# A change to a kernel

A Trainium2 kernel in raw Bass for eight cores. Each change is traced through the code before it is run; then its result is given, and at the end why.

## The inputs

From the reference program:

~~~python
D_MODEL = 1024
BATCH = 1
SEQ = 16384
DEPTH = 1
DEC_BATCH = 8
DEC_SEQ = 32
PAST_LEN = 4096
CHUNK = 64
MIX_WIDTH = D_MODEL
CONV_WIDTH = MIX_WIDTH // 2
CONV_HEADS = 8
CONV_K = 3
CONV_HIST = CONV_K - 1
POOL_WIDTH = MIX_WIDTH - CONV_WIDTH
POOL_WINDOWS = (2, 4, 8, 16)
POOL_GROUPS = len(POOL_WINDOWS)
POOL_GROUP = POOL_WIDTH // POOL_GROUPS
POOL_HIST = max(POOL_WINDOWS) - 1
IN_COLS = 3 * CONV_WIDTH + POOL_WIDTH
D_FF = 4 * D_MODEL
PLE_DIM = 256
EPS = 1e-6
kernel_name = "hybrid_conv_pool_streaming_encoder_step"
def setup_inputs(seed: int = 0) -> dict:
    key = jax.random.key(seed)
    ks = jax.random.split(key, 24)
    f32 = jnp.float32
    nrm = lambda k, s, sc: jax.random.normal(k, s, f32) * sc
    gain = lambda k, s: 1.0 + 0.05 * jax.random.normal(k, s, f32)
    return {
        "x_prompt": nrm(ks[0], (BATCH, SEQ, D_MODEL), 1.0),
        "x_sample": nrm(ks[1], (DEC_BATCH, DEC_SEQ, D_MODEL), 1.0),
        "state_conv": nrm(ks[2], (DEPTH, DEC_BATCH, CONV_HIST, CONV_WIDTH), 1.0),
        "state_pool": nrm(ks[3], (DEPTH, DEC_BATCH, POOL_HIST, POOL_WIDTH), 1.0),
        "p_prompt": nrm(ks[4], (DEPTH, BATCH, SEQ, PLE_DIM), 1.0),
        "p_sample": nrm(ks[5], (DEPTH, DEC_BATCH, DEC_SEQ, PLE_DIM), 1.0),
        "g_mix": gain(ks[6], (DEPTH, D_MODEL)),
        "w_in": nrm(ks[7], (DEPTH, D_MODEL, IN_COLS), D_MODEL ** -0.5),
        "w_conv": nrm(ks[8], (DEPTH, CONV_K, CONV_WIDTH), CONV_K ** -0.5),
        "w_pool": nrm(ks[9], (DEPTH, POOL_GROUPS, POOL_GROUP, POOL_GROUP), POOL_GROUP ** -0.5),
        "pool_scale": gain(ks[10], (DEPTH, POOL_WIDTH)),
        "w_out": nrm(ks[11], (DEPTH, MIX_WIDTH, D_MODEL), MIX_WIDTH ** -0.5),
        "g_mlp": gain(ks[12], (DEPTH, D_MODEL)),
        "w_up": nrm(ks[13], (DEPTH, D_MODEL, D_FF), D_MODEL ** -0.5),
        "w_down": nrm(ks[14], (DEPTH, D_FF, D_MODEL), D_FF ** -0.5),
        "g_ple": gain(ks[15], (DEPTH, D_MODEL)),
        "w_ple": nrm(ks[16], (DEPTH, PLE_DIM, D_MODEL), PLE_DIM ** -0.5),
        "w_ple_gate": nrm(ks[17], (DEPTH, D_MODEL, D_MODEL), D_MODEL ** -0.5),
        "g_final": gain(ks[18], (D_MODEL,)),
    }
~~~

## The kernel

This version passes the check below. Parts that the changes do not touch are left out, as marked.

~~~python
import numpy as np
import concourse.bass as bass
import concourse.mybir as mybir
from concourse.bass_utils import run_bass_kernel_spmd
F32 = mybir.dt.float32
BF16 = mybir.dt.bfloat16
AF = mybir.ActivationFunctionType
ALU = mybir.AluOpType
NCORES = 8
D = 1024
KD = 8
NPT = 2048
NSAMP = 32
NTOK = NPT + NSAMP
NHALO = 16
NT = 5
TN = NTOK // NT
TW0 = TN + NHALO
LASTP = TN - NSAMP
DFF = 4096
NB = 8
FB = DFF // NB
EPS = 1e-6
WINDOWS = (2, 4, 8, 16)
ARENA_BYTES = 212736
ZORDER = [("u", 0), ("u", 1), ("u", 2), ("u", 3), ("v", 0), ("v", 1), ("c", 0), ("c", 1), ("b", 0), ("b", 1),
          ("v", 2), ("v", 3), ("c", 2), ("c", 3), ("b", 2), ("b", 3)]
ZBASE = {"b": 0, "c": 512, "v": 1024, "u": 1536}
CHUNK_COLS = tuple(ZBASE[kind] + 128 * c for kind, c in ZORDER[::2])
CHUNK_OF = {zc: (i // 2, i % 2) for i, zc in enumerate(ZORDER)}
NCST = 16 + 64 + 68 + 32
# ... lines 32 to 34 left out
class Prog:
    ENGS = ("pe", "act", "dve", "pool", "sp")
    def __init__(self, nc):
        self.nc = nc
        self.nodes = []
        self.wr = {}
        self.rd = {}
        self.where = {}
        self.near = {}
        self._cms = []
        self.esem = {e: self._new_sem("s_" + e) for e in ("pe", "act", "dve", "pool")}
    def _new_sem(self, name):
        cm = self.nc.semaphore(name)
        h = cm.__enter__()
        self._cms.append(cm)
        return h
    def close(self):
        for cm in reversed(self._cms):
            cm.__exit__(None, None, None)
    def place(self, key, off, nbytes):
        lo, hi = off, off + nbytes
        mine = []
        for k, (a, b) in self.where.items():
            if a < hi and lo < b:
                mine.append(k)
                self.near[k].append(key)
        assert key not in self.where, key
        self.where[key] = (lo, hi)
        self.near[key] = mine
    def _note(self, engs, fns, cost, reads, writes):
        n = Node()
        n.i, n.engs, n.fns, n.cost = len(self.nodes), engs, fns, cost
        n.preds, n.succs, n.dma, n.flight, n.sem, n.table, n.store = set(), [], False, 0.0, None, None, False
# ... lines 68 to 82 left out
        return n
    def op(self, engs, fns, cost, reads=(), writes=(), table=None):
        if not isinstance(engs, tuple):
            engs = (engs,)
        if not isinstance(fns, (list, tuple)):
            fns = [fns]
        n = self._note(engs, list(fns), cost if isinstance(cost, tuple) else (cost,) * len(engs), reads, writes)
        n.table = table
        return n
    def dma(self, queue, fn, kb, reads=(), writes=(), store=False, after=()):
        n = self._note((queue,), [fn], (0.7,), reads, writes)
        n.preds.update(after)
        n.dma, n.flight, n.store = True, kb / 330.0, store
        n.sem = self._new_sem("d%d" % n.i)
        return n
    def schedule(self):
        nodes = self.nodes
        for n in nodes:
            n.preds = sorted(n.preds, key=lambda m: m.i)
            for m in n.preds:
                m.succs.append(n)
        at, t = {}, 10.0
        for n in nodes:
            if n.engs == ("pe",):
                t += n.cost[0]
                at[n.i] = t
        self.landing = {}
        for _ in range(5):
            self._pass(at, t)
            at = {n.i: self.est[n.i][1] for n in nodes if n.engs == ("pe",)}
            t = max(at.values())
            self._wires()
    def _wires(self):
# ... lines 116 to 120 left out
        while queue:
# ... lines 122 to 125 left out
            for q in active:
                left[q] -= dt / len(active)
                if left[q] < 1e-6:
# ... lines 129 to 132 left out
                    else:
                        del queue[q]
    def _pass(self, at, t):
        nodes = self.nodes
        for n in reversed(nodes):
# ... lines 138 to 149 left out
        place = {q: 0 for q in fixed}
# ... lines 151 to 157 left out
        wire, table = 0.0, None
# ... lines 159 to 208 left out
    def emit(self, block):
# ... lines 210 to 217 left out
        def run(e):
            def body(h):
                seen = {}
                for n in self.order[e]:
# ... lines 222 to 233 left out
                    for f in n.fns:
                        last = f(h)
                    last.then_inc(n.sem, 16 if n.dma else 1)
                if e == "sp":
                    for n in self.nodes:
# ... lines 239 to 246 left out
class Bump:
    def __init__(self, base, limit):
        self.p = base
        self.limit = limit
    def take(self, nbytes):
        nbytes = (nbytes + 63) // 64 * 64
        o = self.p
        self.p += nbytes
        assert self.p <= self.limit, ("SBUF arena overflow", self.p, self.limit)
        return o
def c_act(n):
    return 0.12 + 0.00094 * n
def c_dve(n):
    return 0.15 + 0.00105 * n
def c_acts(n):
    return 0.20 + 0.00097 * n
def c_dves(n):
    return 0.20 + 0.0014 * n
def c_dve2(n):
    return 0.15 + 0.0014 * n
def c_pool(n):
    return 0.12 + 0.0022 * n
def c_pools(n):
    return 0.10 + 0.00105 * n
def c_pe(n):
    return 0.0025 + n / 2400.0
def build_program(debug=False):
    nc = bass.Bass("TRN2", target_bir_lowering=False)
    def din(name, shape):
        return nc.dram_tensor(name, list(shape), F32, kind="ExternalInput").ap()
    def dout(name, shape):
        return nc.dram_tensor(name, list(shape), F32, kind="ExternalOutput").ap()
# ... lines 279 to 284 left out
    w_pool = din("w_pool", (128, 512))
    yt = dout("yt", (NT, 128, KD * TN))
    st_p = dout("st_p", (128, 68)); st_s = dout("st_s", (128, 68))
    arena_cm = nc.sbuf_tensor("arena", [128, ARENA_BYTES // 4], F32)
    arena = arena_cm.__enter__()
    ps_cms = [nc.psum_tensor("ps%d" % i, [128, 512], F32) for i in range(8)]
    PS = [cm.__enter__() for cm in ps_cms]
    pg = Prog(nc)
    def vf32(off, n):
        return arena[:, off // 4: off // 4 + n]
    def vbf(off, n):
        return arena[:, off // 4: off // 4 + n // 2].bitcast(BF16)
    ACCB = 6
    bankrot, kept = [0], {ACCB, ACCB + 1}
    def nextbank():
        while bankrot[0] % 8 in kept:
            bankrot[0] += 1
        b = bankrot[0] % 8
        bankrot[0] += 1
        return b
    per = Bump(0, ARENA_BYTES)
    W = [TW0] + [TN] * (NT - 1)
    X = []
    for t in range(NT):
        o = per.take(KD * W[t] * 4)
        X.append(vf32(o, KD * W[t]).rearrange("p (k n) -> p k n", k=KD))
        for k in range(KD):
            pg.place(("x", t, k), o + k * W[t] * 4, W[t] * 4)
    HBUF, H_o = [], []
    for i in range(3):
        H_o.append(per.take(KD * TW0 * 2))
    o = per.take(NCST * 4); cst = vf32(o, NCST); pg.place(("cst",), o, NCST * 4)
    ccol = cst[:, 0:16]
    invc = cst[:, 16:80].rearrange("p (g n) -> p g n", g=4)
    sthist = cst[:, 80:148].rearrange("p (c n) -> p c n", c=4)
    gcol = cst[:, 148:180].rearrange("p (g k) -> p g k", g=4)
    o = per.take(512); ones = vf32(o, 128); pg.place(("ones",), o, 512)
    o = per.take(64); epsb = vf32(o, 16); pg.place(("epsb",), o, 64)
    o = per.take(KD * TW0 * 4); SQA = vf32(o, KD * TW0)
    SQ = SQA.rearrange("p (k n) -> p k n", k=KD)
    for q in range(4):
        pg.place(("sq", 0, q), o + q * 2 * TW0 * 4, 2 * TW0 * 4)
    for k in range(KD):
        pg.place(("sqk", k), o + k * TW0 * 4, TW0 * 4)
    RT = []
    for i in range(4):
        o = per.take(TW0 * 4); RT.append(vf32(o, TW0)); pg.place(("rt", i), o, TW0 * 4)
    RM = []
    for t in range(NT):
        o = per.take(TN * 4); RM.append(vf32(o, TN)); pg.place(("rm", t), o, TN * 4)
    wout_o = per.take(16384)
    wout = vbf(wout_o, 8192).rearrange("p (h k n) -> p h k n", h=2, k=KD)
    for h in range(2):
        pg.place(("wout", h), wout_o + h * 8192, 8192)
    win_o = per.take(32768)
    win = vbf(win_o, 16384).rearrange("p (h k n) -> p h k n", h=8, k=KD)
    for h in range(8):
        pg.place(("win", h), win_o + h * 4096, 4096)
    R0 = per.p
    r = Bump(R0, ARENA_BYTES)
    MIX = []
    mix_o = r.p
    for w in range(2):
        o = r.take(KD * TN * 2)
        MIX.append(vbf(o, KD * TN).rearrange("p (k n) -> p k n", k=KD))
        for k in range(KD):
            pg.place(("mix", w, k), o + k * TN * 2, TN * 2)
    o = r.take(1024); wpl = vbf(o, 512).rearrange("p (g n) -> p g n", g=4); pg.place(("wpl",), o, 1024)
    class Ctx:
        pass
    def make_ctx(tag, n):
# ... lines 356 to 359 left out
        def piece(name, k, size, dt=4):
            o = c.off[name] = r.take(k * size * dt)
            for i in range(k):
                pg.place((name, tag, i), o + i * size * dt, size * dt)
            v = vf32(o, k * size) if dt == 4 else vbf(o, k * size)
            return v.rearrange("p (k n) -> p k n", k=k)
        c.U = piece("U", 4, n + 15)
# ... lines 367 to 369 left out
        c.S = piece("S", 2, n + 15)
        c.dT = piece("dT", 4, n, 2)
        c.so = vf32(so_o, 68).rearrange("p (c n) -> p c n", c=4); pg.place(("so", tag), so_o, 272)
        return c
    so_o = r.take(68 * 4)
    CP = make_ctx("p", TN)
    CS = make_ctx("s", NSAMP)
    up_o = [win_o, win_o + 16384]
    UPB = [vbf(q, 4096).rearrange("p (k n) -> p k n", k=KD) for q in up_o]
    DNB = [vbf(q + 8192, 4096).rearrange("p (k n) -> p k n", k=4) for q in up_o]
# ... lines 380 to 382 left out
    wgate = vbf(wout_o, 8192).rearrange("p (k n) -> p k n", k=KD); pg.place(("wgate",), wout_o, 16384)
    FT, TMP = [], []
    NFT, NTMP = 4, 6
# ... lines 386 to 401 left out
    PT = []
    for s in range(2):
        o = q.take(2 * TN * 2); PT.append(vbf(o, 2 * TN).rearrange("p (k n) -> p k n", k=2)); pg.place(("pT", s), o, 2 * TN * 2)
    HA = (0, 1, 0, 1, 0)
    HB = (2, 1, 0, 3, 4)
    def xs(t, k, full=False):
        return X[t][:, k, :] if full or t else X[0][:, k, NHALO:TW0]
    def hs(t, k):
        return HBUF[HB[t]][:, k, 0:TN]
    rtrot = [0]
    class Norm:
        def __init__(self, t, stage):
            self.t, self.g, self.full = t, stage, stage == 0
            self.n = W[t] if self.full else TN
        def xg(self):
            t, g, n = self.t, self.g, self.n
            i = (HA if self.full else HB)[t]
            for k in range(KD):
                pg.op("act", lambda e, k=k: e.activation(out=HBUF[i][:, k, 0:n], in_=xs(t, k, self.full), func=AF.Copy,
                                                         scale=gcol[:, g, k:k + 1]),
                      c_acts(n), reads=[("x", t, k), ("cst",)], writes=[("H", i, k)])
        def slot(self):
            if self.g == 1:
                return RM[self.t], ("rm", self.t)
            i = rtrot[0] % 4
            rtrot[0] += 1
            return RT[i][:, 0:self.n], ("rt", i)
        def first(self):
            n = self.n
            self.rt, self.rk = self.slot()
            for q in range(4):
                key, k = ("sq", 0, q), 2 * q
                def square(e, k=k):
                    if e is nc.vector:
                        return e.tensor_tensor(out=SQ[:, k:k + 2, 0:n], in0=X[0][:, k:k + 2, :], in1=X[0][:, k:k + 2, :], op=ALU.mult)
                    return e.activation(out=SQ[:, k:k + 2, 0:n], in_=X[0][:, k:k + 2, :], func=AF.Square)
                pg.op(("act", "dve"), square, (c_act(2 * n), c_dves(2 * n)), reads=[("x", 0, k), ("x", 0, k + 1)], writes=[key])
                pg.op("dve", lambda e, k=k: e.tensor_tensor(out=SQ[:, k, 0:n], in0=SQ[:, k, 0:n], in1=SQ[:, k + 1, 0:n], op=ALU.add),
                      c_dves(n), reads=[key], writes=[key])
        def quarter(self, b, q):
            n = self.n
            pg.op("pe", lambda e: e.matmul(PS[b][:, 0:n], lhsT=ones, rhs=SQ[:, 2 * q, 0:n], start=(q == 0), stop=(q == 3)), 4 * c_pe(n),
                  reads=[("ones",), ("sq", 0, q)], writes=[("ps", b)])
        def pre(self):
            t, n = self.t, self.n
            self.rt, self.rk = self.slot()
            self.src, self.sk = self.rt, self.rk
            adders = "pool" if self.full else ("pool", "dve")
            cost = lambda m: c_pool(m) if self.full else (c_pool(m), c_dves(m))
            xv = X[t] if self.full or t else X[0][:, :, NHALO:TW0]
            for h in range(2):
                base, keys = 4 * h * TW0, [("sq", 0, 2 * h), ("sq", 0, 2 * h + 1)]
                pg.op("act", lambda e, h=h, base=base: e.activation(out=SQA[:, base:base + 4 * n].rearrange("p (k n) -> p k n", k=4),
                                                                    in_=xv[:, 4 * h:4 * h + 4, :], func=AF.Square),
                      c_act(4 * n), reads=[("x", t, 4 * h + i) for i in range(4)], writes=keys)
                for m in (2 * n, n):
                    pg.op(adders, lambda e, m=m, base=base: e.tensor_tensor(out=SQA[:, base:base + m], in0=SQA[:, base:base + m],
                                                                            in1=SQA[:, base + m:base + 2 * m], op=ALU.add),
                          cost(m), reads=keys, writes=keys)
            pg.op(adders, lambda e: e.tensor_tensor(out=self.rt, in0=SQA[:, 0:n], in1=SQA[:, 4 * TW0:4 * TW0 + n], op=ALU.add),
                  cost(n), reads=[("sq", 0, q) for q in range(4)], writes=[self.rk])
        def late(self, last=True):
            top = 3 if last else 5
            t, n, b = self.t, self.n, nextbank()
            rt, rk = self.rt, self.rk = self.slot()
            ri = rk[1]
            at = lambda k: SQA[:, k * TW0:k * TW0 + n]
            for k in range(KD):
                def square(e, k=k):
                    if e is nc.scalar:
                        return e.activation(out=at(k), in_=xs(t, k), func=AF.Square)
                    return e.tensor_tensor(out=at(k), in0=xs(t, k), in1=xs(t, k), op=ALU.mult)
                pg.op(("act", "dve", "pool"), square, (c_act(n), c_dves(n), c_pool(n)), reads=[("x", t, k)], writes=[("sqk", k)])
                if 1 <= k <= top:
                    pg.op("dve", lambda e, k=k: e.tensor_tensor(out=at(0), in0=at(0), in1=at(k), op=ALU.add), c_dves(n),
                          reads=[("sqk", 0), ("sqk", k)], writes=[("sqk", 0)])
            ks = (0,) + tuple(range(top + 1, KD))
            for i, k in enumerate(ks):
                pg.op("pe", lambda e, i=i, k=k: e.matmul(PS[b][:, 0:n], lhsT=ones, rhs=at(k), start=(i == 0), stop=(i == len(ks) - 1)), 4 * c_pe(n),
                      reads=[("ones",), ("sqk", k)], writes=[("ps", b)])
            pg.op("act", lambda e: e.activation(out=rt[:, 0:1], in_=epsb[:, 0:1], func=AF.Sqrt), 0.2,
                  reads=[("tmp", i) for i in range(NTMP)], writes=[rk], table="sqrt")
            self.root(b, 1 if last else 2)
            if not last:
                pg.op("act", lambda e: e.activation(out=RT[(ri + 1) % 4][:, 0:1], in_=epsb[:, 0:1], func=AF.Sigmoid), 0.2,
                      reads=[("ps", b)], writes=[("rt", (ri + 1) % 4)], table="sigmoid")
        def root(self, b, parts):
            n, rt, rk = self.n, self.rt, self.rk
            pg.op("act", lambda e: e.activation(out=rt, in_=PS[b][:, 0:n], func=AF.Sqrt, bias=epsb[:, 0:1], scale=1.0 / D),
                  c_acts(n), reads=[("ps", b), ("epsb",)], writes=[rk], table="sqrt")
            q = (n + parts - 1) // parts
            for a in range(0, n, q):
                pg.op("dve", lambda e, a=a: e.reciprocal(out=rt[:, a:min(a + q, n)], in_=rt[:, a:min(a + q, n)]), 0.06 + 0.0065 * q,
                      reads=[rk], writes=[rk])
        def S(self):
            n, b = self.n, nextbank()
            pg.op("pe", lambda e: e.matmul(PS[b][:, 0:n], lhsT=ones, rhs=self.src, start=True, stop=True), 4 * c_pe(n),
                  reads=[("ones",), self.sk], writes=[("ps", b)])
            self.end(b)
        def end(self, b):
            n, rt, rk = self.n, self.rt, self.rk
            self.root(b, 4)
            if self.full:
                r2, r2k = self.r2, self.r2k = self.slot()
                pg.op("act", lambda e: e.activation(out=r2, in_=rt, func=AF.Square), c_act(n), reads=[rk], writes=[r2k])
        def y(self, shared=()):
            t, g, n = self.t, self.g, self.n
            for k in range(KD):
                if k in shared:
                    pg.op("act", lambda e, k=k: e.activation(out=xs(t, k), in_=xs(t, k), func=AF.Copy, scale=gcol[:, g, k:k + 1]),
                          c_acts(n), reads=[("x", t, k), ("cst",)], writes=[("x", t, k)])
                    pg.op("pool", lambda e, k=k: e.tensor_tensor(out=xs(t, k), in0=xs(t, k), in1=self.rt, op=ALU.mult),
                          c_pool(n), reads=[("x", t, k), self.rk], writes=[("x", t, k)])
                else:
                    pg.op("dve", lambda e, k=k: e.scalar_tensor_tensor(out=xs(t, k), in0=xs(t, k), scalar=gcol[:, g, k:k + 1],
                                                                       in1=self.rt, op0=ALU.mult, op1=ALU.mult),
                          c_dve2(n), reads=[("x", t, k), self.rk, ("cst",)], writes=[("x", t, k)])
                if k % 2 == 1:
                    src = X[t][:, k - 1:k + 1, NHALO:TW0] if t == 0 else X[t][:, k - 1:k + 1, :]
                    pg.dma("sp", lambda e, k=k, src=src: e.dma_start(
                        out=yt[t][:, (k - 1) * TN:(k + 1) * TN].rearrange("p (k n) -> p k n", k=2), in_=src), 2 * TN / 2.0,
                        reads=[("x", t, k - 1), ("x", t, k)], store=True)
    def segs(t):
        if t == 0:
            return [(CP, 0, TN, NHALO)]
        if t < NT - 1:
            return [(CP, 0, TN, 0)]
        return [(CP, 0, LASTP, 0), (CS, LASTP, NSAMP, 0)]
    def zmm(t, kind, c, split=False):
        b, (ch, half), zn, hi = nextbank(), CHUNK_OF[(kind, c)], W[t], HA[t]
        fns = [lambda e, k=k: e.matmul(PS[b][:, 0:zn], lhsT=win[:, ch, k, half * 128:half * 128 + 128], rhs=HBUF[hi][:, k, 0:zn],
                                       start=(k == 0), stop=(k == 7)) for k in range(KD)]
        if split:
            for k in range(KD):
                pg.op("pe", fns[k], c_pe(zn), reads=[("win", ch), ("H", hi, k)], writes=[("ps", b)])
        else:
            pg.op("pe", fns, KD * c_pe(zn), reads=[("win", ch)] + [("H", hi, k) for k in range(KD)], writes=[("ps", b)])
        return b
    def zev(t, kind, c, b):
        for seg in segs(t):
            zevac(t, kind, c, b, c % 2, N1[t], *seg)
        if t < NT - 1 and kind in ("u", "c"):
            name, buf, n = ("U", CP.U, 15) if kind == "u" else ("hcv", CP.hcv, 2)
            pg.op("act", lambda e: e.copy(out=buf[:, c, 0:n], in_=buf[:, c, TN:TN + n]), 0.22,
                  reads=[(name, "p", c)], writes=[(name, "p", c)])
    def zevac(t, kind, c, b, slot, N, C, p0, n, hist):
        T = C.tag
        mo = 0 if C is CP else LASTP
        z0 = p0 + hist
        if kind == "u":
# ... lines 552 to 598 left out
    def pmgroup(t, c):
        b = nextbank()
        ss = segs(t)
        pg.op("pe", [lambda e, C=C, n=n, mo=(0 if C is CP else LASTP): e.matmul(PS[b][:, mo:mo + n], lhsT=wpl[:, c, :], rhs=C.dT[:, c, 0:n],
                                                                               start=True, stop=True) for C, _, n, _ in ss],
              c_pe(TN), reads=[("wpl",)] + [("dT", C.tag, c) for C, _, _, _ in ss], writes=[("ps", b)])
        pg.op("act", lambda e: e.activation(out=MIX[t % 2][:, 4 + c, :], in_=PS[b][:, 0:TN], func=AF.Copy, scale=ccol[:, 12 + c:13 + c]),
              c_act(TN), reads=[("ps", b), ("cst",)], writes=[("mix", t % 2, 4 + c)])
    def addback(t, d, b):
        pg.op("dve", lambda e: e.tensor_tensor(out=xs(t, d), in0=xs(t, d), in1=PS[b][:, 0:TN], op=ALU.add), c_dve(TN),
              reads=[("ps", b), ("x", t, d)], writes=[("x", t, d)])
    def ogroup(t, d):
        b = nextbank()
        order = (4, 5, 6, 7, 0, 1, 2, 3)
        pg.op("pe", [lambda e, k=k, ki=ki: e.matmul(PS[b][:, 0:TN], lhsT=wout[:, d // 4, k, (d % 4) * 128:(d % 4) * 128 + 128],
                                                    rhs=MIX[t % 2][:, k, :], start=(ki == 0), stop=(ki == 7))
                     for ki, k in enumerate(order)], KD * c_pe(TN),
              reads=[("mix", t % 2, k) for k in range(KD)] + [("wout", d // 4)], writes=[("ps", b)])
        addback(t, d, b)
    def state_out(C, n, dst):
        T = C.tag
        pg.op("dve", lambda e: e.tensor_copy(out=C.so[:, :, 0:2], in_=C.hcv[:, :, n:n + 2]), 0.1,
              reads=[("hcv", T, c) for c in range(4)], writes=[("so", T)])
        pg.op("dve", lambda e: e.tensor_copy(out=C.so[:, :, 2:17], in_=C.U[:, :, n:n + 15]), 0.15,
              reads=[("U", T, c) for c in range(4)] + [("so", T)], writes=[("so", T)])
        pg.dma("sp", lambda e: e.dma_start(out=dst.rearrange("p (c n) -> p c n", c=4), in_=C.so), 34, reads=[("so", T)], store=True)
    def load_up(j):
        pg.dma("pool", lambda e: e.dma_start(out=UPB[j % 2], in_=w_up[j % NB].rearrange("p (k n) -> p k n", k=KD)), 2048, writes=[("up", j % 2)])
    def load_dn(j):
        pg.dma("pool", lambda e: e.dma_start(out=DNB[j % 2], in_=w_down[j % NB].rearrange("p (k n) -> p k n", k=4)), 2048, writes=[("dn", j % 2)])
    rrot = [0]
    def ugroup(j, t, w, c):
        b, rs, hi = nextbank(), rrot[0] % NTMP, HB[t]
        rrot[0] += 1
        pg.op("pe", [lambda e, k=k: e.matmul(PS[b][:, 0:TN], lhsT=UPB[j % 2][:, k, c * 128:(c + 1) * 128], rhs=hs(t, k),
                                             start=(k == 0), stop=(k == 7)) for k in range(KD)], KD * c_pe(TN),
              reads=[("up", j % 2)] + [("H", hi, k) for k in range(KD)], writes=[("ps", b)])
        pg.op("dve", lambda e: e.scalar_tensor_tensor(out=TMP[rs], in0=PS[b][:, 0:TN], scalar=0.0, in1=RM[t], op0=ALU.max, op1=ALU.mult),
              c_dve(TN), reads=[("ps", b), ("rm", t)], writes=[("tmp", rs)])
        pg.op("act", lambda e: e.activation(out=FT[w % NFT][:, c, :], in_=TMP[rs], func=AF.Square), c_act(TN),
              reads=[("tmp", rs)], writes=[("fT", w % NFT, c)])
    def dgroup(jw, t, d):
        b = nextbank()
        prs = [(j, w, k) for j, w in jw for k in range(4)]
        pg.op("pe", [lambda e, i=i, j=j, w=w, k=k: e.matmul(PS[b][:, 0:TN], lhsT=DNB[j % 2][:, k, d * 128:(d + 1) * 128],
                                                            rhs=FT[w % NFT][:, k, :], start=(i == 0), stop=(i == len(prs) - 1))
                     for i, (j, w, k) in enumerate(prs)], len(prs) * c_pe(TN),
              reads=[("fT", w % NFT, k) for _, w, k in prs] + [("dn", j % 2) for j, _ in jw], writes=[("ps", b)])
        addback(t, d, b)
    def cple(t, d):
        bp = nextbank()
        pg.op("pe", [lambda e, k=k: e.matmul(PS[bp][:, 0:TN], lhsT=wple[:, k, d * 128:(d + 1) * 128], rhs=PT[t % 2][:, k, :],
                                             start=(k == 0), stop=(k == 1)) for k in range(2)], 2 * c_pe(TN),
              reads=[("pT", t % 2), ("wple",)], writes=[("ps", bp)])
        return bp
    def cgate(t, d):
        hi, bg = HB[t], nextbank()
        pg.op("pe", [lambda e, k=k: e.matmul(PS[bg][:, 0:TN], lhsT=wgate[:, k, d * 128:(d + 1) * 128], rhs=hs(t, k),
                                             start=(k == 0), stop=(k == 7)) for k in range(KD)], KD * c_pe(TN),
              reads=[("H", hi, k) for k in range(KD)] + [("wgate",)], writes=[("ps", bg)])
        return bg
    def cmm(t, d):
        return cple(t, d), cgate(t, d)
    def cev(t, d, banks):
        (bp, bg), qs, N = banks, rrot[0] % NTMP, N3[t]
        rrot[0] += 1
        pg.op("dve", lambda e: e.tensor_tensor(out=TMP[qs], in0=PS[bg][:, 0:TN], in1=N.rt, op=ALU.mult), c_dve(TN),
              reads=[("ps", bg), N.rk], writes=[("tmp", qs)])
        pg.op("act", lambda e: e.activation(out=TMP[qs], in_=TMP[qs], func=AF.Sigmoid), c_act(TN),
              reads=[("tmp", qs)], writes=[("tmp", qs)], table="sigmoid")
        pg.op("dve", lambda e: e.tensor_tensor(out=TMP[qs], in0=PS[bp][:, 0:TN], in1=TMP[qs], op=ALU.mult), c_dve(TN),
              reads=[("ps", bp), ("tmp", qs)], writes=[("tmp", qs)])
        pg.op(("pool", "dve"), lambda e: e.tensor_tensor(out=xs(t, d), in0=xs(t, d), in1=TMP[qs], op=ALU.add), (c_pool(TN), c_dves(TN)),
              reads=[("tmp", qs), ("x", t, d)], writes=[("x", t, d)])
    def loadp(t):
        pg.dma("pool", lambda e: e.dma_start(out=PT[t % 2], in_=ppt[t].rearrange("p (k n) -> p k n", k=2)), 416,
               writes=[("pT", t % 2)])
    N1 = [Norm(t, 0) for t in range(NT)]
    N2 = [Norm(t, 1) for t in range(NT)]
    N3 = [Norm(t, 2) for t in range(NT)]
    NL = [Norm(t, 3) for t in range(NT)]
    def loadwin(h, after=()):
        return pg.dma("pool", lambda e: e.dma_start(out=win[:, h, :, :], in_=w_in[h].rearrange("p (k n) -> p k n", k=KD)), 1024,
                      writes=[("win", h)], after=after)
    def loadx(t, after):
        return [pg.dma("sp", lambda e, hf=hf: e.dma_start(out=X[t][:, 4 * hf:4 * hf + 4, :],
                                                          in_=xt[t - 1][:, 4 * hf * TN:(4 * hf + 4) * TN].rearrange("p (k n) -> p k n", k=4)),
                       4 * TN / 2.0, writes=[("x", t, 4 * hf + i) for i in range(4)], after=after) for hf in range(2)]
    pg.dma("sp", lambda e: e.dma_start(out=cst, in_=cstd), 90, writes=[("cst",)])
    wq = [loadwin(0)]
    for q in range(4):
        pg.dma("sp", lambda e, q=q: e.dma_start(out=X[0][:, 2 * q:2 * q + 2, :],
                                                in_=xt0[:, 2 * q * TW0:(2 * q + 2) * TW0].rearrange("p (k n) -> p k n", k=2)),
               1.6 * TW0, writes=[("x", 0, 2 * q), ("x", 0, 2 * q + 1)])
    pg.op("dve", lambda e: e.memset(epsb, EPS), 0.1, writes=[("epsb",)])
    pg.op("dve", lambda e: e.memset(ones, 1.0), 0.1, writes=[("ones",)])
    pg.op("act", lambda e: e.activation(out=RT[3][:, 0:1], in_=epsb[:, 0:1], func=AF.Sqrt), 0.2, reads=[("epsb",)],
          writes=[("rt", 3)], table="sqrt")
    for h in range(1, 8):
        wq.append(loadwin(h))
    pg.dma("pool", lambda e: e.dma_start(out=wpl, in_=w_pool.rearrange("p (g n) -> p g n", g=4)), 128, writes=[("wpl",)])
    wo = [pg.dma("pool", lambda e, h=h: e.dma_start(out=wout[:, h, :, :], in_=w_out[h].rearrange("p (k n) -> p k n", k=KD)), 2048,
                 writes=[("wout", h)]) for h in range(2)]
    x1 = loadx(1, [wq[1]])
    loadx(4, loadx(3, loadx(2, [wo[0]])))
    pg.op("dve", lambda e: e.tensor_copy(out=CS.hcv[:, :, 0:2], in_=sthist[:, :, 0:2]), 0.1, reads=[("cst",)],
          writes=[("hcv", "s", c) for c in range(4)])
    pg.op("dve", lambda e: e.tensor_copy(out=CS.U[:, :, 0:15], in_=sthist[:, :, 2:17]), 0.1, reads=[("cst",)],
          writes=[("U", "s", c) for c in range(4)])
    def zhold(t, lo, hi):
        held = []
        for i in range(lo, hi):
            kind, c = ZORDER[i]
            b = zmm(t, kind, c, split=(t == 0 and i == 0))
            held.append((kind, c, b))
            kept.add(b)
        return held
    def zflush(t, held):
        for kind, c, b in held:
            if t > 0 and kind == "u":
                pmgroup(t - 1, c)
            kept.discard(b)
            zev(t, kind, c, b)
    def zrun(t, lo, hi):
        for i in range(lo, hi):
            zflush(t, zhold(t, i, i + 1))
# ... lines 725 to 745 left out
    sb = nextbank()
# ... lines 747 to 749 left out
    held = zhold(0, 0, 1)
# ... lines 751 to 759 left out
    held = zhold(1, 0, 2)
# ... lines 761 to 768 left out
    L = NT - 1
# ... lines 770 to 775 left out
    def up(j, t):
        w = fw[0]
        fw[0] += 1
        for c in range(4):
            ugroup(j, t, w, c)
        return (j, w)
    def down(jw, t, mid=()):
        mid = dict(mid)
        for d in range(KD):
            dgroup(jw, t, d)
            for st in mid.get(d, ()):
                st()
    def gate(t, d):
        cev(t, d, cmm(t, d))
    N2[2].xg()
    N2[2].pre()
    a0 = up(0, 0)
    for c in range(4):
# ... lines 794 to 796 left out
    for d in range(KD):
        ogroup(L, d)
    down([a0], 0)
    pg.dma("pool", lambda e: e.dma_start(out=wgate, in_=w_gate.rearrange("p (k n) -> p k n", k=KD)), 4096, writes=[("wgate",)])
    pg.dma("pool", lambda e: e.dma_start(out=wple, in_=w_ple.rearrange("p (k n) -> p k n", k=2)), 1024, writes=[("wple",)])
    loadp(0)
    loadp(1)
# ... lines 804 to 806 left out
    N2[4].xg()
    N2[3].pre()
    down([a1], 1)
    N2[3].S()
    prev = (a2, 2)
    runs = [(j, (0, 1, 2)) for j in range(1, NB)] + [(j, (3, 4)) for j in range(3)] + [(j, (3,)) for j in range(3, NB)]
    runs += [(j, (4,)) for j in range(NB - 1, 2, -1)]
    steps = [(r, j, t) for r, (j, ts) in enumerate(runs) for t in ts]
    A = next(i for i, (r, j, t) in enumerate(steps) if t == 3)
    def after(r):
        j = 0 if r < 0 else runs[r][0]
        for k, _ in runs[r + 1:]:
            if k % 2 == j % 2:
                return None if k == j else k
        return None
    mids = {}
    def at(i, d, f):
        mids.setdefault(i, {}).setdefault(d, []).append(f)
    for g in range(3):
        i = A + 4 * g
        at(i, 7, N3[g].S)
        for d in range(KD):
            at(i + 1 + d // 4, 2 * (d % 4) + 1, lambda g=g, d=d: gate(g, d))
        at(i + 3, 7, NL[g].S)
    i = A + 12
    at(i, 4, N3[3].S)
    for d, (k, w) in enumerate(((0, 5), (0, 7), (1, 1), (1, 3), (1, 5), (1, 7), (2, 1), (2, 3))):
        at(i + k, w, lambda d=d: gate(3, d))
    at(i + 2, 3, NL[3].pre)
    at(i + 3, 3, NL[3].S)
    for i, (r, j, t) in enumerate(steps):
        a = up(j, t)
        if (i + 1 == len(steps) or steps[i + 1][0] != r) and after(r) is not None:
            load_up(after(r))
        if i == 1:
            N2[4].pre()
        if i == 3:
            N2[4].S()
        q = i - A
        g, ph = q // 4, q % 4
        if 0 <= q:
            if ph == 0:
                if 0 < g < 4:
                    NL[g - 1].y(range(KD))
                    if g + 1 < NT:
                        loadp(g + 1)
                if g < 3:
                    N3[g].xg()
                    N3[g].pre()
            elif ph == 3 and g < 3:
                NL[g].pre()
        down([prev[0]], prev[1], mids.get(i, {}))
        if i == A + 15:
            NL[3].y(range(KD))
        if i == 0 or steps[i - 1][0] != r:
            if after(r - 1) is not None:
                load_dn(after(r - 1))
        if i == A + 11:
            N3[3].xg()
            N3[3].pre()
        prev = (a, t)
    down([prev[0]], prev[1])
    N3[4].xg()
    held = []
    for d in range(6):
        held.append(cgate(4, d))
        kept.add(held[d])
    N3[4].late(last=False)
    for d in range(KD):
        bp = cple(4, d)
        if d >= 6:
            held.append(cgate(4, d))
        cev(4, d, (bp, held[d]))
        kept.discard(held[d])
    NL[4].late()
    NL[4].y((1, 4, 7))
    pg.schedule()
    if debug:
        return pg
    with nc.Block() as block:
        pg.emit(block)
    pg.close()
    for cm in reversed(ps_cms):
        cm.__exit__(None, None, None)
    arena_cm.__exit__(None, None, None)
    return nc
def _cst(core, w_conv, pool_scale, sconv, spool, gains):
    out = np.empty((128, NCST), np.float32)
    out[:, 0:12] = w_conv.reshape(12, 128).T
    out[:, 12:16] = pool_scale.reshape(4, 128).T
    for g, w in enumerate(WINDOWS):
        cnt = np.minimum(np.arange(16) + 1, w) if core == 0 else np.full(16, w)
        out[:, 16 + 16 * g:32 + 16 * g] = (1.0 / cnt.astype(np.float32))[None, :]
    hist = np.concatenate([sconv, spool], axis=0).reshape(17, 4, 128)
    out[:, 80:148] = hist.transpose(2, 1, 0).reshape(128, 68)
    out[:, 148:180] = np.stack(gains).reshape(32, 128).T
    return out
def _rows(w, k):
    return np.ascontiguousarray(w.reshape(k, 128, -1).transpose(1, 0, 2).reshape(128, -1))
def kernel(x_prompt, x_sample, state_conv, state_pool, p_prompt, p_sample, g_mix, w_in, w_conv,
# ... lines 907 to 921 left out
    for c in range(NCORES):
# ... lines 923 to 925 left out
        m["xt0"] = _rows(np.concatenate([halo, tok[:TN]], axis=0).T, KD)
        m["xt"] = np.stack([_rows(tok[t * TN:(t + 1) * TN].T, KD) for t in range(1, NT)])
        pt = np.concatenate([ppr[c * NPT:(c + 1) * NPT], psmp[c]], axis=0)
        m["ppt"] = np.stack([_rows(pt[t * TN:(t + 1) * TN].T, 2) for t in range(NT)])
# ... lines 930 to 937 left out
    def state(a):
        return np.ascontiguousarray(a.reshape(128, 4, 17).transpose(2, 1, 0).reshape(17, 512))
    last = state(rs[NCORES - 1]["st_p"])
# ... lines 941 to 944 left out
~~~

## The check

Each version is built for the chip and then run in the instruction-level simulator with its race detector on. The run must end, and the outputs must be finite and agree with the reference within bounds. A version can fail by a data race, a semaphore race, a deadlock, NaN or inf, wrong values, a read of memory that it has not written, or a refusal by the build. The simulator fills memory that was never written with NaN and refuses most reads of bytes that still belong to an earlier tile.

## Change 1, to the kernel above

~~~diff
--- before.py
+++ after.py
@@ -326,9 +326,9 @@
         pg.place(("sq", 0, q), o + q * 2 * TW0 * 4, 2 * TW0 * 4)
     for k in range(KD):
         pg.place(("sqk", k), o + k * TW0 * 4, TW0 * 4)
-    RT = []
+    RT, RT_o = [], []
     for i in range(4):
-        o = per.take(TW0 * 4); RT.append(vf32(o, TW0)); pg.place(("rt", i), o, TW0 * 4)
+        o = per.take(TW0 * 4); RT.append(vf32(o, TW0)); pg.place(("rt", i), o, TW0 * 4); RT_o.append(o)
     RM = []
     for t in range(NT):
         o = per.take(TN * 4); RM.append(vf32(o, TN)); pg.place(("rm", t), o, TN * 4)
@@ -460,31 +460,37 @@
                           cost(m), reads=keys, writes=keys)
             pg.op(adders, lambda e: e.tensor_tensor(out=self.rt, in0=SQA[:, 0:n], in1=SQA[:, 4 * TW0:4 * TW0 + n], op=ALU.add),
                   cost(n), reads=[("sq", 0, q) for q in range(4)], writes=[self.rk])
-        def late(self, last=True):
-            top = 3 if last else 5
+        def late(self):
+            top = 5
             t, n, b = self.t, self.n, nextbank()
             rt, rk = self.rt, self.rk = self.slot()
             ri = rk[1]
-            at = lambda k: SQA[:, k * TW0:k * TW0 + n]
             for k in range(KD):
-                def square(e, k=k):
-                    if e is nc.scalar:
-                        return e.activation(out=at(k), in_=xs(t, k), func=AF.Square)
-                    return e.tensor_tensor(out=at(k), in0=xs(t, k), in1=xs(t, k), op=ALU.mult)
-                pg.op(("act", "dve", "pool"), square, (c_act(n), c_dves(n), c_pool(n)), reads=[("x", t, k)], writes=[("sqk", k)])
+                self.square(k, ("act", "dve", "pool"))
                 if 1 <= k <= top:
-                    pg.op("dve", lambda e, k=k: e.tensor_tensor(out=at(0), in0=at(0), in1=at(k), op=ALU.add), c_dves(n),
-                          reads=[("sqk", 0), ("sqk", k)], writes=[("sqk", 0)])
+                    pg.op(("dve", "pool"), lambda e, k=k: e.tensor_tensor(out=self.at(0), in0=self.at(0), in1=self.at(k), op=ALU.add),
+                          (c_dves(n), c_pool(n)), reads=[("sqk", 0), ("sqk", k)], writes=[("sqk", 0)])
             ks = (0,) + tuple(range(top + 1, KD))
             for i, k in enumerate(ks):
-                pg.op("pe", lambda e, i=i, k=k: e.matmul(PS[b][:, 0:n], lhsT=ones, rhs=at(k), start=(i == 0), stop=(i == len(ks) - 1)), 4 * c_pe(n),
-                      reads=[("ones",), ("sqk", k)], writes=[("ps", b)])
+                self.onesum(b, k, i == 0, i == len(ks) - 1)
             pg.op("act", lambda e: e.activation(out=rt[:, 0:1], in_=epsb[:, 0:1], func=AF.Sqrt), 0.2,
                   reads=[("tmp", i) for i in range(NTMP)], writes=[rk], table="sqrt")
-            self.root(b, 1 if last else 2)
-            if not last:
-                pg.op("act", lambda e: e.activation(out=RT[(ri + 1) % 4][:, 0:1], in_=epsb[:, 0:1], func=AF.Sigmoid), 0.2,
-                      reads=[("ps", b)], writes=[("rt", (ri + 1) % 4)], table="sigmoid")
+            self.root(b, 2)
+            pg.op("act", lambda e: e.activation(out=RT[(ri + 1) % 4][:, 0:1], in_=epsb[:, 0:1], func=AF.Sigmoid), 0.2,
+                  reads=[("ps", b)], writes=[("rt", (ri + 1) % 4)], table="sigmoid")
+        def at(self, k):
+            return SQA[:, k * TW0:k * TW0 + self.n]
+        def square(self, k, engs):
+            t, n = self.t, self.n
+            cost = {"act": c_act(n), "dve": c_dves(n), "pool": c_pool(n)}
+            def square(e):
+                if e is nc.scalar:
+                    return e.activation(out=self.at(k), in_=xs(t, k), func=AF.Square)
+                return e.tensor_tensor(out=self.at(k), in0=xs(t, k), in1=xs(t, k), op=ALU.mult)
+            pg.op(engs, square, tuple(cost[e] for e in engs), reads=[("x", t, k)], writes=[("sqk", k)])
+        def onesum(self, b, k, start, stop):
+            pg.op("pe", lambda e: e.matmul(PS[b][:, 0:self.n], lhsT=ones, rhs=self.at(k), start=start, stop=stop), 4 * c_pe(self.n),
+                  reads=[("ones",), ("sqk", k)], writes=[("ps", b)])
         def root(self, b, parts):
             n, rt, rk = self.n, self.rt, self.rk
             pg.op("act", lambda e: e.activation(out=rt, in_=PS[b][:, 0:n], func=AF.Sqrt, bias=epsb[:, 0:1], scale=1.0 / D),
@@ -504,6 +510,37 @@
             if self.full:
                 r2, r2k = self.r2, self.r2k = self.slot()
                 pg.op("act", lambda e: e.activation(out=r2, in_=rt, func=AF.Square), c_act(n), reads=[rk], writes=[r2k])
+        def finish(self, b, pooled):
+            t, g, n = self.t, self.g, self.n
+            rt, rk = self.slot()
+            pg.op("act", lambda e: e.activation(out=rt[:, 0:1], in_=epsb[:, 0:1], func=AF.Sqrt), 0.2,
+                  reads=[("tmp", i) for i in range(NTMP)], writes=[rk], table="sqrt")
+            for k in pooled:
+                pg.op("act", lambda e, k=k: e.activation(out=xs(t, k), in_=xs(t, k), func=AF.Copy, scale=gcol[:, g, k:k + 1]),
+                      c_acts(n), reads=[("x", t, k), ("sqk", k), ("cst",)], writes=[("x", t, k)])
+            pg.op("act", lambda e: e.activation(out=rt, in_=PS[b][:, 0:n], func=AF.Sqrt, bias=epsb[:, 0:1], scale=1.0 / D),
+                  c_acts(n), reads=[("ps", b), ("epsb",)], writes=[rk], table="sqrt")
+            cut = (0, 3 * n // 4, n)
+            for i in range(2):
+                lo, hi = cut[i], cut[i + 1]
+                pg.place(("end", i), RT_o[rk[1]] + lo * 4, (hi - lo) * 4)
+                pg.op("dve", lambda e, lo=lo, hi=hi: e.reciprocal(out=rt[:, lo:hi], in_=rt[:, lo:hi]), 0.06 + 0.0065 * (hi - lo),
+                      reads=[("end", i)], writes=[("end", i)])
+                pg.op("act", lambda e, lo=lo, hi=hi: e.copy(out=PS[b][:, lo:hi], in_=rt[:, lo:hi]), c_acts(hi - lo),
+                      reads=[("end", i)], writes=[("ps", b)])
+            for k in range(KD):
+                if k in pooled:
+                    pg.op("pool", lambda e, k=k: e.tensor_tensor(out=xs(t, k), in0=xs(t, k), in1=rt, op=ALU.mult),
+                          c_pool(n), reads=[("x", t, k), rk], writes=[("x", t, k)])
+                else:
+                    pg.op("dve", lambda e, k=k: e.scalar_tensor_tensor(out=xs(t, k), in0=xs(t, k), scalar=gcol[:, g, k:k + 1],
+                                                                       in1=PS[b][:, 0:n], op0=ALU.mult, op1=ALU.mult),
+                          c_dve(n), reads=[("x", t, k), ("ps", b), ("cst",)], writes=[("x", t, k)])
+            for ks in ((0, 1), (2, 3), (4, 5), (6,), (7,)):
+                lo, hi = ks[0], ks[-1] + 1
+                pg.dma("sp", lambda e, lo=lo, hi=hi: e.dma_start(
+                    out=yt[t][:, lo * TN:hi * TN].rearrange("p (k n) -> p k n", k=hi - lo), in_=X[t][:, lo:hi, :]), (hi - lo) * TN / 2.0,
+                    reads=[("x", t, k) for k in ks], store=True)
         def y(self, shared=()):
             t, g, n = self.t, self.g, self.n
             for k in range(KD):
@@ -651,25 +688,27 @@
                                              start=(k == 0), stop=(k == 1)) for k in range(2)], 2 * c_pe(TN),
               reads=[("pT", t % 2), ("wple",)], writes=[("ps", bp)])
         return bp
-    def cgate(t, d):
-        hi, bg = HB[t], nextbank()
+    def cgate(t, d, ks=range(KD), bg=None):
+        hi, bg = HB[t], nextbank() if bg is None else bg
         pg.op("pe", [lambda e, k=k: e.matmul(PS[bg][:, 0:TN], lhsT=wgate[:, k, d * 128:(d + 1) * 128], rhs=hs(t, k),
-                                             start=(k == 0), stop=(k == 7)) for k in range(KD)], KD * c_pe(TN),
-              reads=[("H", hi, k) for k in range(KD)] + [("wgate",)], writes=[("ps", bg)])
+                                             start=(k == 0), stop=(k == 7)) for k in ks], len(ks) * c_pe(TN),
+              reads=[("H", hi, k) for k in ks] + [("wgate",)], writes=[("ps", bg)])
         return bg
     def cmm(t, d):
         return cple(t, d), cgate(t, d)
-    def cev(t, d, banks):
+    def cev(t, d, banks, inps=False):
         (bp, bg), qs, N = banks, rrot[0] % NTMP, N3[t]
         rrot[0] += 1
         pg.op("dve", lambda e: e.tensor_tensor(out=TMP[qs], in0=PS[bg][:, 0:TN], in1=N.rt, op=ALU.mult), c_dve(TN),
               reads=[("ps", bg), N.rk], writes=[("tmp", qs)])
         pg.op("act", lambda e: e.activation(out=TMP[qs], in_=TMP[qs], func=AF.Sigmoid), c_act(TN),
               reads=[("tmp", qs)], writes=[("tmp", qs)], table="sigmoid")
-        pg.op("dve", lambda e: e.tensor_tensor(out=TMP[qs], in0=PS[bp][:, 0:TN], in1=TMP[qs], op=ALU.mult), c_dve(TN),
-              reads=[("ps", bp), ("tmp", qs)], writes=[("tmp", qs)])
-        pg.op(("pool", "dve"), lambda e: e.tensor_tensor(out=xs(t, d), in0=xs(t, d), in1=TMP[qs], op=ALU.add), (c_pool(TN), c_dves(TN)),
-              reads=[("tmp", qs), ("x", t, d)], writes=[("x", t, d)])
+        out, key = (PS[bp][:, 0:TN], ("ps", bp)) if inps else (TMP[qs], ("tmp", qs))
+        pg.op("dve", lambda e: e.tensor_tensor(out=out, in0=PS[bp][:, 0:TN], in1=TMP[qs], op=ALU.mult), c_dve(TN),
+              reads=[("ps", bp), ("tmp", qs)], writes=[key])
+        pg.op("dve" if inps else "pool" if t == NT - 1 else ("pool", "dve"),
+              lambda e: e.tensor_tensor(out=xs(t, d), in0=xs(t, d), in1=out, op=ALU.add),
+              c_dve(TN) if inps else c_pool(TN) if t == NT - 1 else (c_pool(TN), c_dves(TN)), reads=[key, ("x", t, d)], writes=[("x", t, d)])
     def loadp(t):
         pg.dma("pool", lambda e: e.dma_start(out=PT[t % 2], in_=ppt[t].rearrange("p (k n) -> p k n", k=2)), 416,
                writes=[("pT", t % 2)])
@@ -830,10 +869,10 @@
         at(i + 3, 7, NL[g].S)
     i = A + 12
     at(i, 4, N3[3].S)
-    for d, (k, w) in enumerate(((0, 5), (0, 7), (1, 1), (1, 3), (1, 5), (1, 7), (2, 1), (2, 3))):
+    for d, (k, w) in enumerate(((0, 5), (0, 6), (0, 7), (1, 1), (1, 2), (1, 4), (1, 5), (1, 7))):
         at(i + k, w, lambda d=d: gate(3, d))
-    at(i + 2, 3, NL[3].pre)
-    at(i + 3, 3, NL[3].S)
+    at(i + 2, 0, NL[3].pre)
+    at(i + 2, 7, NL[3].S)
     for i, (r, j, t) in enumerate(steps):
         a = up(j, t)
         if (i + 1 == len(steps) or steps[i + 1][0] != r) and after(r) is not None:
@@ -855,9 +894,9 @@
                     N3[g].pre()
             elif ph == 3 and g < 3:
                 NL[g].pre()
-        down([prev[0]], prev[1], mids.get(i, {}))
         if i == A + 15:
             NL[3].y(range(KD))
+        down([prev[0]], prev[1], mids.get(i, {}))
         if i == 0 or steps[i - 1][0] != r:
             if after(r - 1) is not None:
                 load_dn(after(r - 1))
@@ -868,18 +907,32 @@
     down([prev[0]], prev[1])
     N3[4].xg()
     held = []
-    for d in range(6):
+    def hold4(d):
         held.append(cgate(4, d))
         kept.add(held[d])
-    N3[4].late(last=False)
+    for d in range(2):
+        held.append(cgate(4, d, range(6)))
+        kept.add(held[d])
+    for d in range(2):
+        cgate(4, d, range(6, KD), held[d])
+    N3[4].late()
+    for d in range(2, 6):
+        hold4(d)
+    N, sb = NL[4], None
     for d in range(KD):
-        bp = cple(4, d)
-        if d >= 6:
-            held.append(cgate(4, d))
-        cev(4, d, (bp, held[d]))
+        cev(4, d, (cple(4, d), held[d]), inps=d >= 6)
         kept.discard(held[d])
-    NL[4].late()
-    NL[4].y((1, 4, 7))
+        if d < 2:
+            hold4(6 + d)
+        N.square(d, ("act", "pool") if d < 4 else ("act",))
+        if d == 4:
+            sb = nextbank()
+            kept.add(sb)
+        if d >= 4:
+            N.onesum(sb, d - 4, d == 4, False)
+    for k in range(4, KD):
+        N.onesum(sb, k, False, k == 7)
+    N.finish(sb, (1, 3, 5))
     pg.schedule()
     if debug:
         return pg
~~~

### Trace

1. The hunks, in order.
- `RT_o` records the byte offsets of the four `RT` slots. No new space.
- `late` loses `last`, fixes `top = 5`, and lets the `at(0)` adds run on DVE or Pool. `at`, `square` and `onesum` become methods (keys `sqk`, `ps`).
- New `finish`: an `rt` slot, new keys `("end", i)`, ScalarE copies into `PS[b]`, multiplies on Pool and DVE, five stores to `yt[4]`.
- `cgate` takes a k range and a bank. `cev` with `inps` writes its product into `PS[bp]`; tile 4's add otherwise goes to Pool.
- Gates of tile 3, `NL[3].pre` and `NL[3].S` move earlier.
- `NL[3].y` moves before `down` at `A + 15`.
- The tail is rewritten: split gate groups, `hold4`, bank `sb`, `finish(sb, (1, 3, 5))`.

2. Does tile 3 keep its order? `A` = 7·3 = 21, and the steps from A run (0,3),(0,4),(1,3),(1,4),(2,3),(2,4),(3,3)…(7,3) at A+10, then (7,4)…(3,4) at A+11…A+15. The last `down` of tile 3 runs at A+11, followed by `N3[3].xg()` and `pre()`. `N3[3].S` sits at (A+12, d=4) and the first gate at (A+12, 5). The eighth gate is at (A+13, 7), `NL[3].pre` at (A+14, 0), `NL[3].S` at (A+14, 7), and `y` at the start of A+15's second half. `loadp(3)` at q=8 fills `PT[1]` before these gates. Every producer precedes its consumer in program order.

3. Do `RT` slots collide? The `slot()` calls give `NL[2]` s, `N3[3]` s+1, `NL[3]` s+2, `N3[4].late` s+3, and `finish` s+4 ≡ s. The dummy Sigmoid in `late` writes `RT[(ri + 1) % 4]`, which is slot s, last read by `NL[2].y` at q=12. It declares `writes=[("rt", (ri + 1) % 4)]`, so those reads come before it.

4. Can `nextbank` spin or hand out a live bank? The release of banks 6 and 7 from `kept` is left out. The old tail held six banks and then called `nextbank`, which terminates only if at least one of them had been released. With both free and rotation start 0, the tail runs as follows.
- held0=0, held1=1, `late` b=2, held2..5 = 3,4,5,6.
- d=0: `cple`→7, discard 0, held6=0. `held` has six entries, so `held[6]` is the new one.
- d=1: `cple`→2, after `root` read bank 2; discard 1, held7=7.
- d=2: bank 1. d=3: bank 2. d=4: bank 3, discard 5, `sb`=4.
- d=5: bank 5. d=6: bank 6. d=7: skips 7 and takes 0, discarded after `cev(4, 6)`.

At most six banks are held. With one bank still reserved, `cple` reuses `late`'s bank at d=0 and d=1, and the loop still ends. No reuse precedes its reader in program order.

5. Do the split groups accumulate correctly? `cgate(4, d, range(6))` sets `start` at k=0, and `cgate(4, d, range(6, KD), held[d])` adds k=6 and 7 with `stop` at 7. Only bank 1's group lies between the two halves of bank 0's. The Trainium skill, page PSUM — Partial Sum Buffer, says a first matmul clears the written-bits of its own bank only. It warns about two open groups in one bank; these groups use separate banks, both in `kept`.

6. Does `sb` sum all eight squares? d=4..7 issue `onesum` for k=0..3 with `start` at d=4, and the closing loop adds k=4..7 with `stop` at 7. Each `N.square(d, …)` follows `cev(4, d)` and reads `("x", 4, d)`. It writes `("sqk", d)` after `late`'s adds and matmuls read that key. `late` itself sums k=1..5 into 0 and then multiplies 0, 6 and 7, as `last=False` did before. Each term enters exactly once.

7. Are the new operands legal?
- `inps` (d=6, 7): DVE `tensor_tensor(out=PS[bp], in0=PS[bp], in1=TMP)` has one PSUM input and writes fp32. The add that follows has one PSUM input and is forced to `"dve"`.
- `finish`: ScalarE writes fp32 into PSUM, and the DVE `scalar_tensor_tensor` takes only `in1` from PSUM. The same skill page allows 4-byte writes and a single PSUM tensor input.
- Pool touches only `xs`, `rt`, `TMP` and `SQA`, all in SBUF.
- Engine writes leave the written-bits alone, and no matmul targets banks 6 or 0 after their DVE writes, or bank 4 after the copies.

The engine and cost expressions in `cev` pair a string with a float or a tuple with a tuple.

8. Who writes `("end", i)` before its first read? n = 416 and `cut` = (0, 312, 416), which gives bytes 0–1248 and 1248–1664 of the slot, inside its 1728 bytes. Under that name there is no earlier writer; the bytes come from the Sqrt, `writes=[rk]`. `place` runs before the reciprocal is noted. It executes `mine.append(k)` and `self.near[k].append(key)`, which links `end` and `rk` in both directions. The reciprocal can therefore reach the Sqrt through `near`, and the Pool multiply, `reads=[("x", t, k), rk]`, can reach both reciprocals. The lines of `_note` that consult `near` are left out. The printed lines show the link built for both edges.

9. Is there a conflict on bank `sb`? The chain is PE writes, then the ScalarE Sqrt reads, then the reciprocal, then the ScalarE copies, then five DVE reads. All of them name `("ps", b)` except the reciprocal, which touches SBUF only. The two copies cover columns 0..415 and share one write key, and the DVE reads are noted after both. No ScalarE access to the bank is noted after those reads begin.

10. Are the output values right? For k in (1, 3, 5), ScalarE scales x by the gain after the square has read it, a write on `("x", 4, k)`, and Pool then multiplies by `rt`. The other k get (x·g)·(1/rms) from PSUM. The dummy Sqrt writes column 0 before the full Sqrt overwrites it. It reads `epsb` undeclared, but its `tmp` reads descend from roots that declare `("epsb",)`. The stores cover k = 0–1, 2–3, 4–5, 6 and 7, each reading its own x keys, with matching shapes [128, hi−lo, 416].

11. Removed block and semaphores. `NL[4].late()` and `NL[4].y` go, and their edges are rebuilt by the keys in steps 6 to 10. Five stores replace four, which adds one semaphore. Roughly 95 DMA semaphores plus four engine semaphores stay below the 256 on the core, of which some are reserved (the 256 is from the Trainium skill, page Trainium Architecture — The Big Picture). All edges point backward in program order, so the dependency graph has no cycle.

12. Weighing. No printed line yields a certain fault. The riskiest new access is the reciprocal's read of `("end", i)` together with Pool's read of `rk`. It is closed by `pg.place(("end", i), …)` with `self.near[k].append(key)`. A race there is possible only through the omitted `_note`, and the PSUM writes by ScalarE and DVE rank after it. The forecast is a pass.

Verdict before the run: it passes the check (chance of passing: 77 in 100).

### Result

The version passed the check. It also gave the right result on a Trainium2 chip.

## Why change 1 passed

A near version failed with a data race:

~~~text
PsumBankConflict: PSUM bank conflict (core 0): DVE READ(ps0) and the earlier Activation READ(ps0) both use PSUM bank 0, partitions 0-31, and nothing orders them: the earlier instruction is Activation instruction #507 and engine DVE is only synchronized with Activation instructions through #506.
Prior Instruction I-1756 : ACT TensorCopy out=[dt.float32@arena_set+27040:[[53184, 128], [1, 416]]] in=[dt.float32@ps0_set:[[512, 128], [1, 416]]]  update:S[s_act]++1
[cut]
~~~

From that version to this one:

~~~diff
--- before.py
+++ after.py
@@ -327,7 +327,7 @@
     for k in range(KD):
         pg.place(("sqk", k), o + k * TW0 * 4, TW0 * 4)
-    RT = []
+    RT, RT_o = [], []
     for i in range(4):
-        o = per.take(TW0 * 4); RT.append(vf32(o, TW0)); pg.place(("rt", i), o, TW0 * 4)
+        o = per.take(TW0 * 4); RT.append(vf32(o, TW0)); pg.place(("rt", i), o, TW0 * 4); RT_o.append(o)
     RM = []
     for t in range(NT):
@@ -519,11 +519,14 @@
                 pg.op("act", lambda e, k=k: e.activation(out=xs(t, k), in_=xs(t, k), func=AF.Copy, scale=gcol[:, g, k:k + 1]),
                       c_acts(n), reads=[("x", t, k), ("sqk", k), ("cst",)], writes=[("x", t, k)])
-            h = n // 2
-            pg.op("act", lambda e: e.activation(out=PS[b][:, 0:n], in_=PS[b][:, 0:n], func=AF.Sqrt, bias=epsb[:, 0:1], scale=1.0 / D),
-                  c_acts(n), reads=[("ps", b), ("epsb",)], writes=[("ps", b)], table="sqrt")
-            for a in (0, h):
-                pg.op("dve", lambda e, a=a: e.reciprocal(out=PS[b][:, a:a + h], in_=PS[b][:, a:a + h]), 0.06 + 0.0065 * h,
-                      reads=[("ps", b)], writes=[("ps", b)])
-            pg.op("act", lambda e: e.copy(out=rt, in_=PS[b][:, 0:n]), c_act(n), reads=[("ps", b)], writes=[rk])
+            pg.op("act", lambda e: e.activation(out=rt, in_=PS[b][:, 0:n], func=AF.Sqrt, bias=epsb[:, 0:1], scale=1.0 / D),
+                  c_acts(n), reads=[("ps", b), ("epsb",)], writes=[rk], table="sqrt")
+            cut = (0, 3 * n // 4, n)
+            for i in range(2):
+                lo, hi = cut[i], cut[i + 1]
+                pg.place(("end", i), RT_o[rk[1]] + lo * 4, (hi - lo) * 4)
+                pg.op("dve", lambda e, lo=lo, hi=hi: e.reciprocal(out=rt[:, lo:hi], in_=rt[:, lo:hi]), 0.06 + 0.0065 * (hi - lo),
+                      reads=[("end", i)], writes=[("end", i)])
+                pg.op("act", lambda e, lo=lo, hi=hi: e.copy(out=PS[b][:, lo:hi], in_=rt[:, lo:hi]), c_acts(hi - lo),
+                      reads=[("end", i)], writes=[("ps", b)])
             for k in range(KD):
                 if k in pooled:
~~~

The most fragile place is bank `sb` in `finish`, used by ScalarE and DVE after the last `onesum`. The Trainium skill, page PSUM — Partial Sum Buffer, states that two engines on one bank and quadrant at once collide, reads against reads included; the message agrees.

The near version kept the root and the reciprocals in PSUM and ended with `e.copy(out=rt, in_=PS[b][:, 0:n])`, declared `reads=[("ps", b)]`. That is I-1756: a ScalarE TensorCopy of 416 columns out of `ps0`. The message is cut before the DVE instruction, but the only DVE reads of the bank noted after that copy are the `scalar_tensor_tensor` ops with `in1=PS[b][:, 0:n]`, which the diff leaves alone and which also declare only a read of that key. Both readers followed the last reciprocal, and the message says that nothing orders the two.

This version reverses the direction. The Sqrt writes `rt`, the reciprocals run in SBUF, and ScalarE's last accesses are `e.copy(out=PS[b][:, lo:hi], in_=rt[:, lo:hi])` with `writes=[("ps", b)]`. The five DVE reads then depend on a ScalarE write, which also follows the Sqrt's read of the bank.

The second risk is the new key: `pg.place(("end", i), RT_o[rk[1]] + lo * 4, (hi - lo) * 4)` ties the 312 and 104 columns to `rk`, for the Sqrt before and the Pool multiplies after. The run found no race there.

The trace in hindsight. Step 9 decided it: ScalarE's last accesses to `sb` are writes under `("ps", b)`, noted before the five DVE reads. Step 8 rested on the left-out `_note`; the pass shows the `end`/`rk` overlap was ordered in this schedule.

Step 4's "At most six banks are held" stands under its assumption that banks 6 and 7 are free: `kept` holds six after `hold4(5)`, and six again after `hold4(6)` and `hold4(7)`. Its bank numbers rested on an assumed rotation start and on the left-out release of banks 6 and 7. One of them is false: the near version's message puts `finish`'s bank at `ps0`, and the diff to this version leaves the bank rotation alone, so `sb` is bank 0 and not 4, and step 7's "bank 4" falls with it. The other bank numbers in steps 4, 5 and 7 rest on the same assumed start; with all eight banks free, the same pattern of reuse holds from any start. Step 11's "Roughly 95" semaphores was an estimate over left-out lines; the build accepted it.

To carry over. When a change makes ScalarE and DVE use the same PSUM bank in a kernel whose ordering comes from declared read and write keys, check each pair of accesses from the two engines, read against read included, for a write on the bank's key, or a dependency through another key, that orders them.
